# A change to a kernel

A Trainium2 kernel in raw Bass. Each change is traced through the code before it is run; then its result is given, and at the end why.

## The inputs

From the reference program:

~~~python
D_MODEL = 1024
BATCH = 1
SEQ = 256
DEPTH = 2
N_EVEN = (DEPTH + 1) // 2
N_ODD = DEPTH // 2
CHUNK = 64
CONV_K = 4
LN_EPS = 1e-5
NORM_EPS = 1e-6
RET_H = 4
RET_DK = D_MODEL // 8
RET_DV = D_MODEL // 4
ROPE_BASE = 10000.0
ML_H = 4
ML_DK = D_MODEL // 8
ML_DV = D_MODEL // 4
GLA_H = 4
GLA_DK = D_MODEL // 8
GLA_DV = D_MODEL // 4
GLA_RANK = 16
GLA_TAU = 16.0
SSD_HEADDIM = 64
SSD_DINNER = D_MODEL
SSD_H = SSD_DINNER // SSD_HEADDIM
SSD_GROUPS = 4
SSD_HPG = SSD_H // SSD_GROUPS
SSD_N = 128
N_EXPERTS = 16
N_EXPERT_GROUPS = 4
EXPERTS_PER_GROUP = N_EXPERTS // N_EXPERT_GROUPS
TOP_K = 2
GROUP_SCORE_TOPK = 2
D_FF = D_MODEL // 2
DEEPNORM_ALPHA = (2.0 * DEPTH) ** 0.25
DEEPNORM_BETA = (8.0 * DEPTH) ** -0.25
RET_SPLITS = (RET_H * RET_DK, RET_H * RET_DK, RET_H * RET_DV, RET_H * RET_DV)
ML_SPLITS = (ML_H * ML_DK, ML_H * ML_DK, ML_H * ML_DV, ML_H * ML_DV, ML_H, ML_H)
P_AB = sum(RET_SPLITS) + sum(ML_SPLITS)
MIX_AB = RET_H * RET_DV + ML_H * ML_DV
~~~

The reference program's inputs, by name, type and shape:

~~~text
x: float32 [1, 256, 1024]
positions: int32 [1, 256]
w_in_ab: float32 [1, 1024, 6152]
ret_norm_g: float32 [1, 1024]
ml_conv_w: float32 [1, 4, 1024]
ml_conv_b: float32 [1, 1024]
ml_b_i: float32 [1, 4]
ml_b_f: float32 [1, 4]
ml_norm_g: float32 [1, 1024]
w_out_ab: float32 [1, 2048, 1024]
w_in_cd: float32 [1, 1024, 6176]
gla_w_alpha: float32 [1, 16, 512]
gla_b_alpha: float32 [1, 512]
gla_norm_g: float32 [1, 1024]
ssd_conv_w: float32 [1, 4, 2048]
ssd_conv_b: float32 [1, 2048]
ssd_dt_bias: float32 [1, 16]
ssd_a_log: float32 [1, 16]
ssd_d: float32 [1, 16]
ssd_norm_g: float32 [1, 1024]
w_out_cd: float32 [1, 2048, 1024]
w_router: float32 [1024, 16]
b_router: float32 [16]
moe_w_gate: float32 [2, 16, 1024, 512]
moe_w_up: float32 [2, 16, 1024, 512]
moe_w_down: float32 [2, 16, 512, 1024]
ln_mix_g: float32 [2, 1024]
ln_mix_b: float32 [2, 1024]
ln_ffn_g: float32 [2, 1024]
ln_ffn_b: float32 [2, 1024]
~~~

## The kernel

This version passes the check below. Parts that the changes do not touch are left out, as marked.

~~~python
from contextlib import ExitStack
import numpy as np
import concourse.bass as bass
from concourse import mybir
F32 = mybir.dt.float32
I32 = mybir.dt.int32
ALU = mybir.AluOpType
ACT = mybir.ActivationFunctionType
AX = mybir.AxisListType
P = 128
SEQ = 256
TB = SEQ // P
D = 1024
KC = D // P
UNIT = 512
HEADS = 4
DK = 128
DV = 256
FF = 512
# ... lines 20 to 24 left out
GLA_RANK = 16
MIX = 2048
CAUSAL = SEQ + P
# ... lines 28 to 32 left out
GLA_BLOCK = 32
GLA_MID = 15
GLA_CAP = float(np.exp(35.0))
RING = 6
# ... lines 37 to 50 left out
C_ID, C_FREQ, C_CAP = 0, 128, 129
# ... lines 52 to 55 left out
C_ALL = C_RES + P
# ... lines 57 to 65 left out
    half = np.arange(P) % (DK // 2)
# ... lines 67 to 85 left out
MOE_UNITS = 3 * EXPERTS
ROWS_AB = dict(norm=0, conv_w=16, conv_b=48, ln_g=56, ln_b=64, n=72)
ROWS_CD = dict(norm=0, conv_w=16, conv_b=80, b_alpha=96, n=100)
def build(nc, a, out):
    with ExitStack() as ctx:
# ... lines 91 to 95 left out
        bank = [ctx.enter_context(nc.psum_tensor(f"bank{i}", [P, 512], F32)) for i in range(8)]
        ring = sb("ring", [P, RING, KC * UNIT])
        consts = sb("consts", [P, C_ALL])
        h = sb("h", [P, TB, D])
        hT = sb("hT", [P, KC, SEQ])
        feat = sb("feat", [P, 24, SEQ])
        tok = sb("tok", [P, 4, TB, D])
        yT = sb("yT", [P, MIX // P, SEQ])
# ... lines 104 to 106 left out
        cols_cd = sb("cols_cd", [P, ROWS_CD["n"]])
        tail_ab = sb("tail_ab", [P, KC, SLOTS])
        tail_cd = sb("tail_cd", [P, KC, SLOTS])
        w_alpha = sb("w_alpha", [GLA_RANK, HEADS * DK])
# ... lines 111 to 122 left out
        spare = sb("spare", [P, KC * FF // 2])
        ml_den = sb("ml_den", [P, 2, TB])
        prob = spare[:, 0:2 * CAUSAL].rearrange("p (r n) -> p r n", n=CAUSAL)
        gate_row = spare[0:16, 2 * CAUSAL:2 * CAUSAL + 5 * SEQ].rearrange("p (r n) -> p r n", n=SEQ)
# ... lines 127 to 159 left out
        by_chunk = lambda x, n: x.rearrange("p a t -> p (a t)").rearrange("p (k n) -> p k n", n=n)
        token_mix = [by_chunk(yT[:, r:r + 2, :], P) for r in (8, 10, 14, 12)]
# ... lines 162 to 174 stand in the diff
        xg = (feat[:, 0:8, :], hT)
        sil = flat(feat[:, 8:10, :])
        hid = flat(feat[:, 10:12, :])
# ... lines 178 to 202 left out
        ready = [sem(f"bank{i}_ready") for i in range(8)]
        stored = [sem(f"bank{i}_stored") for i in range(8)]
# ... lines 205 to 224 left out
        h_ready = sem("h_ready")
# ... lines 226 to 237 left out
        gate_ok = sem("gate_ok")
# ... lines 239 to 258 left out
        tokens_mixed = sem("tokens_mixed")
# ... lines 260 to 262 left out
        product_done = sem("product_done")
        first_copied = sem("first_copied")
        copied = sem("copied")
        combined = sem("combined")
        activated = sem("activated")
# ... lines 268 to 287 left out
            def claim(self, eng, i, b, k):
                if k:
                    eng.wait_ge(self.stored[b], i * MORE_USES[b] + k)
        uses = [0] * 8
        plan = {}
        fast = {}
        behind = {}
# ... lines 295 to 300 left out
        def fast_job(name):
            plan[name] = {b: uses[b] for b in range(4)}
            fast[name] = len(fast)
            for b in range(4):
                fast_uses[b] = len(fast)
        flip = [0]
        mores = [More(layer) for layer in range(2)]
        def pair_job(name):
            job(name, *((0, 1), (2, 3))[flip[0] % 2])
            flip[0] += 1
# ... lines 311 to 350 left out
        for hd in range(2):
            job(f"s_ret{hd}", 4 + hd % 2)
        job("fix", 5)
        for hd in range(2):
            job(f"y_ret{hd}", 6 + hd % 2)
        for hd in range(2, 4):
            job(f"s_ret{hd}", 4 + hd % 2)
        for hd in range(2, 4):
# ... lines 359 to 361 left out
        for hd in range(2):
            job(f"s_ml{hd}", 4 + hd % 2)
        for hd in range(2):
            job(f"y_ml{hd}", 6 + hd % 2)
        for hd in range(2, 4):
            job(f"s_ml{hd}", 4 + hd % 2)
        for hd in range(2, 4):
# ... lines 369 to 375 left out
        for n in range(2):
            pair_job(f"cd{n}")
        job("cd_sum", 4)
        job("alpha_in", 5)
# ... lines 380 to 403 stand in the diff
            job(f"y_ssd{g}", 6 + g % 2)
# ... lines 405 to 407 left out
        def first_of(name):
            return min(plan[name])
        def wait_ready(eng, name, b):
            eng.wait_ge(ready[b], plan[name][b] + 1)
        def wait_stored(eng, name, b):
            eng.wait_ge(stored[b], plan[name][b] + 1)
        def unit_no(layer, n):
            return layer * (LAYER_UNITS + MOE_UNITS) + n
# ... lines 416 to 418 left out
        def freed(n, half=1):
# ... lines 420 to 467 left out
        second_list = [
# ... lines 469 to 471 left out
            (w_alpha[:, :], a["gla_w_alpha"][0]),
            (ssd_par[:, 0:1], a["ssd_dt_bias"].rearrange("o n -> n o")),
# ... lines 474 to 480 stand in the diff
            return bank[part or (0, 3)[fast[name] % 2]][:, 0:SEQ]
# ... lines 482 to 484 left out
        def place(name, t, c):
# ... lines 486 to 499 stand in the diff
            def load(par, count):
                for dst, src in par:
                    sp.dma_start(dst, src).then_inc(count, 16)
            sp.dma_start(consts[:, 0:C_CAP], a["consts"][:, 0:C_CAP]).then_inc(ident_in, 16)
            for b in range(TB):
                sp.dma_start(h[:, b, :], a["x"][0, b * P:(b + 1) * P, :]).then_inc(x_in[b], 16)
            def stream(n, dst, src):
                if n >= RING:
                    sp.wait_ge(*freed(n - RING))
                half = dst.shape[1] // 2
                sp.dma_start(dst[:, 0:half, :], src[:, 0:half, :]).then_inc(ring_full[n % RING], 16)
# ... lines 511 to 513 left out
            for layer, (units, w_out) in enumerate(((AB_UNITS, "w_out_ab"), (CD_UNITS, "w_out_cd"))):
# ... lines 515 to 534 left out
                def stream_two(n, k, src, half, es=range(2)):
                    rows = slice(half * k // 2, (half + 1) * k // 2)
# ... lines 537 to 553 left out
                def stream_quarters():
                    n = n0 + 6
                    for q in range(4):
# ... lines 557 to 560 left out
                        rows = slice(2 * q, 2 * q + 2)
# ... lines 562 to 564 left out
                def fetch_early(j, half):
                    unit = src_of_early[j]
# ... lines 567 to 628 left out
        def _(pool):
# ... lines 630 to 634 left out
            def mix_weights(name):
                unit, w = fast[name], unit_weights(name)
                pool.wait_ge(weights_mixed, 3 * unit + 1)
                nc.gpsimd.tensor_tensor(w[:, 0:4, SEQ:], w[:, 0:4, SEQ:], w[:, 0:4, 0:SEQ], ALU.subtract) \
                    .then_inc(pool_mixed, 1)
# ... lines 640 to 643 left out
            for n, (g, b, l) in enumerate(lns):
# ... lines 645 to 647 left out
                elif n == 3:
                    wait_ready(pool, f"up1_{EARLY_PAIR // 2}{EARLY_PAIR % 2}", 3)
# ... lines 650 to 665 stand in the diff
            pool.wait_ge(ln_in, 128)
# ... lines 667 to 672 left out
        def _(pe):
# ... lines 674 to 682 stand in the diff
                for t in range(TB):
# ... lines 684 to 702 left out
            def feature_unit(name, n, columns, qs=range(2), lead=None):
# ... lines 704 to 717 left out
            def token_unit(name, n, ts=range(TB), ks=range(KC)):
                unit_in(n)
                w = ring[:, n % RING, :].rearrange("p (k n) -> p k n", k=KC)
                for t in ts:
                    b = list(plan[name])[t]
                    for k in ks:
                        if k == 0:
                            claim(name, b)
                        if t == 0 and k == KC // 2:
                            rest_in(n)
                        last = mm(bank[b][:, :], hT[:, k, t * P:(t + 1) * P], w[:, k, :], k == 0, k == KC - 1)
                        if k == KC - 1:
                            last.then_inc(ready[b], 1)
            def product(name, part, x, y, first):
# ... lines 732 to 745 left out
            def weight_block(n, kh, c):
                return ring[:, n % RING, :].rearrange("p (k n) -> p k n", k=KC)[:, 4 * kh:4 * kh + 4,
                                                                               c * SEQ:(c + 1) * SEQ]
            def first_product(name, n):
                b = (0, 3)[fast[name] % 2]
                if plan[name][b]:
                    pe.wait_ge(stored[b], plan[name][b])
                if fast[name] > 1:
                    pe.wait_ge(copied, 3 * (fast[name] - 1))
                unit_in(n)
                product(name, 0, token_block(0, 0), weight_block(n, 0, 0), True).then_inc(first_done, 1)
            def other_products(name, n, fill=None, gap=None):
                unit, sums = fast[name], mixes(name)
# ... lines 759 to 761 left out
                if unit:
                    pe.wait_ge(combined, 3 * unit - 2)
                product(name, 1, token_block(0, 1), weight_block(n, 1, 0), True).then_inc(product_done, 1)
# ... lines 765 to 786 stand in the diff
            plain = lambda w, k, m: w[:, k, m * P:(m + 1) * P]
            pairs = lambda w, k, m: w[:, k, (m // 2) * SEQ + m % 2:(m // 2 + 1) * SEQ:2]
            def weights_out(layer, u, t, ks=range(4), halves=range(2), done=False):
# ... lines 790 to 1234 left out
            def more_experts(layer, it, i):
                w = mores[layer]
                n0 = unit_no(layer, LAYER_UNITS)
                def weights(pair, j, k):
                    n = n0 + j
                    pe.wait_ge(w.full[n % RING], it * 32 + 16 * (pair + 1))
                    unit = ring[:, n % RING, :].rearrange("p (k n) -> p k n", k=k)
# ... lines 1242 to 1253 left out
                for pair in range(2):
                    rows = lambda k, e: slots_of(xg[0][:, k, :], pair, e)
# ... lines 1256 to 1309 left out
            def turned_half(k):
                if k % 4 == 0:
                    for t in range(TB):
                        wait_stored(pe, f"ffn_turn{t}", list(plan[f"ffn_turn{t}"])[k // 4])
            feature_unit("cd0", unit_no(1, 0), plain, lead=turned_half)
# ... lines 1315 to 1341 stand in the diff
                pe.wait_ge(kscale, hd + 1)
                mm(bank[b][:, P:SEQ], k_far[:, hd % 2, :], dec[:, hd, SEQ:])
                for i in range(SEQ // GLA_BLOCK):
                    j, c = i // 4, i * GLA_BLOCK
                    last = mm(bank[b][:, j * P + c:j * P + c + GLA_BLOCK], k_blocks[:, i, :],
                              feat[:, hd, c:c + GLA_BLOCK])
                last.then_inc(ready[b], 1)
            def y_gla(hd):
# ... lines 1350 to 1377 stand in the diff
            feature_unit("cd8", unit_no(1, 8), plain)
            for u in (6, 7):
                for bb in plan[f"cd{u}"]:
                    wait_stored(pe, f"cd{u}", bb)
# ... lines 1382 to 1389 left out
            def s_ssd(g):
                b = first_of(f"s_ssd{g}")
                claim(f"s_ssd{g}", b)
                if g == 0:
                    for u in (8, 9):
                        for bb in plan[f"cd{u}"]:
                            wait_stored(pe, f"cd{u}", bb)
                score_group(b, feat[:, 16 + g, :], feat[:, 20 + g, :], full).then_inc(ready[b], 1)
            def y_ssd(g):
# ... lines 1399 to 1418 left out
            def sq_ssd(g):
                b = first_of(f"sq_ssd{g}")
                claim(f"sq_ssd{g}", b)
                pe.wait_ge(sq_ready, 2 * g + 2)
# ... lines 1423 to 1438 stand in the diff
            weights_out(1, 1, 0)
            y_ssd(3)
# ... lines 1441 to 1464 left out
        def _(act):
# ... lines 1466 to 1472 left out
            def fn(o, i, f, **kw):
                return nc.scalar.activation(o, i, f, **kw)
# ... lines 1475 to 1481 left out
            def token_unit(name, f, ts=range(TB)):
                i, half = tok_sets[name]
                for t in ts:
                    b = list(plan[name])[t]
                    wait_ready(act, name, b)
                    fn(tok[:, i, t, half * 512:(half + 1) * 512], bank[b][:, :], f).then_inc(stored[b], 1)
            def first_copy(name):
                act.wait_ge(first_done, fast[name] + 1)
                if name == "ab8":
                    act.wait_ge(weights_mixed, 3 * fast["ab7"] + 3)
                fn(place(name, 0, 0), held_part(name, 0), ACT.Copy).then_inc(first_copied, 1)
            def sum_copy(name, *which):
                for i in which:
                    act.wait_ge(product_done, 5 * fast[name] + (2, 3, 4)[i])
                    fn(place(name, *((1, 0), (1, 1), (0, 1))[i]), held_part(name, 0), ACT.Copy).then_inc(copied, 1)
            def activate(name, f):
                i, half = tok_sets[name]
                for t in range(TB):
                    wait_unit(act, name, t)
                    x = tok[:, i, t, half * 512:(half + 1) * 512]
                    fn(x, x, f).then_inc(activated, 1)
# ... lines 1503 to 1522 left out
            def y_turns(layer, cols, parts):
                for n in parts:
                    b = list(plan[f"yturn{layer}_{n}"])[1]
                    wait_ready(act, f"yturn{layer}_{n}", b)
                    for k in range(2):
# ... lines 1528 to 1535 stand in the diff
                       scale=cols[:, w0 + tile0 + m:w0 + tile0 + m + 1],
                       bias=cols[:, b0 + tile0 + m:b0 + tile0 + m + 1]).then_inc(conv_first, 1)
                    act.wait_ge(conv_sum, n_done + m + 1)
                    ins = fn(feat[:, first + m, :], feat[:, first + m, :], ACT.Silu)
                    if m % 2:
                        ins.then_inc(stored[b], 1)
# ... lines 1542 to 1710 left out
            for t in range(TB):
                b = list(plan[f"ffn_turn{t}"])[1]
                wait_ready(act, f"ffn_turn{t}", b)
# ... lines 1714 to 1716 left out
                             scale=cols_ab[:, g:g + 1], bias=cols_ab[:, c:c + 1])
# ... lines 1718 to 1728 stand in the diff
            fn(flat(gtmp), flat(gtmp), ACT.Ln, bias=1.0).then_inc(gate_b, 1)
            def gla_head(hd):
                act.wait_ge(dec_arg, hd + 1)
                fn(dec[:, hd, 0:SEQ], dec[:, hd, 0:SEQ], ACT.Exp, scale=1.0 / GLA_TAU).then_inc(dec_done, 1)
                fn(dec[:, hd, SEQ:], bcum[:, hd, P:], ACT.Exp, scale=1.0 / GLA_TAU,
# ... lines 1734 to 1757 stand in the diff
            conv_unit("cd7", 12, cols_cd, ROWS_CD["conv_w"] + 48, ROWS_CD["conv_b"], 4, 12)
            y_turns(1, cols_cd, (0, 1))
            def ssd_exps(g):
                for r in range(4):
# ... lines 1762 to 1771 stand in the diff
                    fn(yT[:, KC + 2 * g + c, :], feat[:, KC + 2 * g + c, :], ACT.Square).then_inc(sq_ready, 1)
            def norm_rows(g):
# ... lines 1774 to 1780 left out
# ... lines 1781 to 1789 stand in the diff
# ... lines 1790 to 1799 left out
        def _(dve):
# ... lines 1801 to 1848 left out
# ... lines 1849 to 1865 stand in the diff
                    dve.wait_ge(product_done, 5 * unit - 2)
                V.tensor_tensor(sums[1], w[:, 4:8, SEQ:], w[:, 0:4, SEQ:], ALU.subtract).then_inc(weights_mixed, 1)
                dve.wait_ge(weights_mixed, 3 * unit + 1)
                V.tensor_tensor(sums[0], sums[1], w[:, 0:4, 0:SEQ], ALU.add).then_inc(weights_mixed, 1)
            def mix_last(name):
                unit, w, sums = fast[name], unit_weights(name), mixes(name)
                dve.wait_ge(product_done, 5 * unit + 1)
                dve.wait_ge(weights_mixed, 3 * unit + 2)
                V.tensor_tensor(w[:, 4:8, 0:SEQ], w[:, 4:8, 0:SEQ], sums[0], ALU.subtract).then_inc(weights_mixed, 1)
            def blend(name, *which):
                unit = fast[name]
                for i in which:
                    dve.wait_ge(product_done, 5 * unit + (1, 3, 5)[i])
                    if i == 0:
                        dve.wait_ge(first_copied, unit + 1)
                    else:
                        dve.wait_ge(copied, 3 * unit + (2 if i == 1 else 1))
                    o = place(name, *((0, 0), (1, 1), (1, 0))[i])
                    V.tensor_tensor(o, o, held_part(name, 1 if i == 0 else 2), ALU.add).then_inc(combined, 1)
# ... lines 1885 to 1902 left out
            for (dst, n), b in zip(((cols_ab, ROWS_AB["n"]), (cols_cd, ROWS_CD["n"])), plan["params"]):
                wait_ready(dve, "params", b)
# ... lines 1905 to 1914 stand in the diff
            G = gate_row[0:HEADS, :, :]
            link(V.tensor_scalar(G[:, 0, :], bank[b0][0:HEADS, SEQ:512], ml_bias[:, 1:2], None, ALU.add))
            V.tensor_scalar(G[:, 2, :], bank[b0][0:HEADS, 0:SEQ], ml_bias[:, 0:1], None, ALU.add) \
                .then_inc(stored[b0], 1)
# ... lines 1919 to 1934 left out
            b0 = first_of("gate_cols")
# ... lines 1936 to 1983 left out
            def logits_fixed():
                b0 = first_of("fix")
# ... lines 1986 to 2040 left out
            def raw_taps(first, raw0, ms, n_done):
                for i, m in enumerate(ms):
                    dve.wait_ge(conv_first, n_done + i + 1)
                    for back in (1, 2, 3):
                        o = feat[:, first + m, back:SEQ]
                        c = ROWS_AB["conv_w"] + (3 - back) * 8 + raw0 + m
# ... lines 2047 to 2054 stand in the diff
                        o = feat[:, first + m, back:SEQ]
                        c = w0 + (3 - back) * n_tiles + tile0 + m
                        ins = V.scalar_tensor_tensor(
                            out=o, in0=bank[b][:, (m % 2) * SEQ:(m % 2 + 1) * SEQ - back],
                            scalar=cols[:, c:c + 1], in1=o, op0=ALU.mult, op1=ALU.add)
                        link(ins) if back < 3 else ins.then_inc(conv_sum, 1)
# ... lines 2061 to 2333 left out
            def unit_norm(t):
                b = 4 + 2 * t
                V.tensor_scalar(h[:, t, 0:512], bank[b][:, :], mv[:, t, 0:1], rstd[:, t:t + 1],
                                ALU.subtract, ALU.mult).then_inc(stored[b], 1)
# ... lines 2338 to 2343 left out
            unit_norm(1)
# ... lines 2345 to 2350 stand in the diff
                    for b in plan[f"ffn_turn{t}"]:
                        wait_ready(dve, f"ffn_turn{t}", b)
# ... lines 2353 to 2355 left out
                    V.tensor_tensor(h[:, t, :], h[:, t, :], lnp[:, 1, :], ALU.add).then_inc(h_ready, 1)
# ... lines 2357 to 2362 stand in the diff
                                  bank[b][:, :]).then_inc(stored[b], 1)
# ... lines 2364 to 2367 left out
            wait_ready(dve, "alpha_in", 5)
            step(V.tensor_copy(G[:, 0, :], bank[5][0:16, 0:SEQ]))
            V.tensor_scalar(G[:, 4, :], bank[5][0:16, SEQ:], ssd_par[:, 0:1], None, ALU.add).then_inc(stored[5], 1)
# ... lines 2371 to 2376 stand in the diff
            link(V.tensor_scalar(G[:, 1, :], G[:, 2, :], ssd_par[:, 1:2], -1.0, ALU.mult, ALU.mult))
            V.tensor_tensor_scan(G[:, 3, :], ones_row[0:16, :], G[:, 1, :], 0.0, ALU.mult, ALU.add) \
                .then_inc(gate_ok, 1)
            for q, b in enumerate(plan["alpha"]):
                wait_ready(dve, "alpha", b)
                for hd in (2 * q, 2 * q + 1):
                    ins = V.tensor_scalar(bcum[:, hd, :], bank[b][:, (hd % 2) * SEQ:(hd % 2 + 1) * SEQ],
                                          cols_cd[:, ROWS_CD["b_alpha"] + hd:ROWS_CD["b_alpha"] + hd + 1], None,
                                          ALU.add)
# ... lines 2386 to 2396 stand in the diff
            V.tensor_scalar(route[:, 5, :, :], bank[b0][:, 32:64].rearrange("p (t n) -> p t n", t=TB), -1.0,
                            None, ALU.mult).then_inc(stored[b0], 1)
# ... lines 2399 to 2422 left out
            def p_gla(hd):
                b = first_of(f"s_gla{hd}")
                if hd > 1:
                    wait_ready(dve, f"y_gla{hd - 2}", first_of(f"y_gla{hd - 2}"))
                decayed(f"s_gla{hd}", b, hd, QK_SCALE, cmask, 0).then_inc(stored[b], 1)
# ... lines 2428 to 2433 left out
            def y_gla(hd):
                b = first_of(f"y_gla{hd}")
                wait_ready(dve, f"y_gla{hd}", b)
# ... lines 2437 to 2444 stand in the diff
                                                 op0=ALU.mult, op1=ALU.mult)
# ... lines 2446 to 2458 stand in the diff
            y_gla(3)
            taps("cd6", 8, cols_cd, cw, 16, 0, 8)
            taps("cd7", 12, cols_cd, cw, 16, 4, 12)
# ... lines 2462 to 2494 left out
            def ssd_gate(g):
                b = first_of(f"y_ssd{g}")
                wait_ready(dve, f"y_ssd{g}", b)
                for c in range(2):
                    x = feat[:, KC + 2 * g + c, :]
                    ins = V.scalar_tensor_tensor(out=x, in0=x, scalar=ssd_dc[:, 2 * g + c:2 * g + c + 1],
                                                 in1=bank[b][:, c * SEQ:(c + 1) * SEQ], op0=ALU.mult, op1=ALU.add)
# ... lines 2502 to 2509 stand in the diff
            def ssd_norm(g):
                dve.wait_ge(rms_ready, g + 1)
                dve.wait_ge(sq_arg, 2 * g + 2)
                for c in range(2):
                    k = KC + 2 * g + c
                    V.scalar_tensor_tensor(out=yT[:, k, :], in0=feat[:, k, :], scalar=cols_cd[:, k:k + 1],
                                           in1=inv_rms[:, g % 2, :], op0=ALU.mult, op1=ALU.mult).then_inc(y_cols, 1)
# ... lines 2517 to 2526 stand in the diff
            ssd_args(3)
# ... lines 2528 to 2568 left out
~~~

## The check

Each version is built for the chip and then run in the instruction-level simulator with its race detector on. The run must end, and the outputs must be finite and agree with the reference within bounds. A version can fail by a data race, a semaphore race, a deadlock, NaN or inf, wrong values, a read of memory that it has not written, or a refusal by the build. The simulator fills memory that was never written with NaN and refuses most reads of bytes that still belong to an earlier tile.

## Change 1, to the kernel above

~~~diff
--- before.py
+++ after.py
@@ -162,13 +162,14 @@
         weight_mix = [[by_chunk(x[:, 4 * i:4 * i + 4, :], SEQ) for i in range(2)]
                       for x in (rows_of(tok[:, 2, :, :]), feat[:, 0:8, :])]
         conv_raw = rows_of(tok[:, 3, :, :])
+        token_mix = (token_mix, [by_chunk(conv_raw[:, r:r + 2, :], P) for r in (0, 2, 4, 6)])
         dec = yT[:, 0:6, :].rearrange("p a t -> p (a t)").rearrange("p (r n) -> p r n", n=CAUSAL)
         by_head = lambda x: x.rearrange("p a t -> p (a t)").rearrange("p (r n) -> p r n", n=CAUSAL)
-        ssd_dec = (by_head(feat[:, 0:6, :]), tok[:, 1, :, :].rearrange("p a t -> p (a t)")[:, 0:4 * CAUSAL]
+        ssd_dec = (spare[:, 0:4 * CAUSAL].rearrange("p (r n) -> p r n", n=CAUSAL), tok[:, 1, :, :].rearrange("p a t -> p (a t)")[:, 0:4 * CAUSAL]
                    .rearrange("p (r n) -> p r n", n=CAUSAL))
         inv_rms = feat[:, 6:8, :]
         cum_rows = tok[:, 2, :, :].rearrange("p a t -> p (a t)").rearrange("p (r n) -> p r n", n=SEQ)
-        z_rows = tok[:, 3, :, :].rearrange("p a t -> p (a t)").rearrange("p (r n) -> p r n", n=SEQ)
+        z_rows = yT[:, 8:16, :]
         cum_out = nc.dram_tensor("cum_out", (SSD_HEADS, SEQ), F32, kind="Internal").ap()
         mlexp = feat[:, 16:22, :].rearrange("p a t -> p (a t)").rearrange("p (r n) -> p r n", n=CAUSAL)
         flat = lambda x: x.rearrange("p a t -> p (a t)")
@@ -380,24 +381,23 @@
         job("alpha", 6, 7)
         job("dt_cols", 4)
         for n in range(2, 6):
-            pair_job(f"cd{n}")
+            fast_job(f"cd{n}")
         for hd in range(2):
             job(f"s_gla{hd}", 4 + hd % 2)
-        pair_job("cd6")
         for hd in range(2):
             job(f"y_gla{hd}", 6 + hd % 2)
-        pair_job("cd7")
         for hd in range(2, 4):
             job(f"s_gla{hd}", 4 + hd % 2)
-        pair_job("cd8")
         for hd in range(2, 4):
             job(f"y_gla{hd}", 6 + hd % 2)
+        for n in range(6, 10):
+            pair_job(f"cd{n}")
         job("yturn1_0", 4, 5)
         job("yturn1_1", 6, 7)
         for n in range(4):
             job(f"xs_turn{n}", 4 + n)
-        for n in range(9, 12):
-            pair_job(f"cd{n}")
+        for n in range(10, 12):
+            fast_job(f"cd{n}")
         job("mix1", 0, 1, 2, 3)
         for g in range(GROUPS):
             job(f"s_ssd{g}", 4 + g % 2)
@@ -474,7 +474,11 @@
             (ssd_par[:, 1:2], a["ssd_a_log"].rearrange("o n -> n o")),
             (ssd_d[:, :], a["ssd_d"].to_broadcast([P, SSD_HEADS])),
         ]
-        LATE_UNITS = ("ab8", "ab9", "ab10", "ab11")
+        LATE_UNITS = ("ab8", "ab9", "ab10", "ab11", "cd10", "cd11")
+        def unit_of(name):
+            return unit_no(("ab", "cd").index(name[:2]), int(name[2:]))
+        def token_sums(name):
+            return token_mix[name[:2] == "cd"]
         def mixes(name):
             return weight_mix[name in LATE_UNITS]
         def fast_bank(name, part):
@@ -486,14 +490,14 @@
             if name in tok_sets:
                 i, half = tok_sets[name]
                 return tok[:, i, t, half * 512 + c * SEQ:half * 512 + (c + 1) * SEQ]
-            m = {"ab6": 0, "ab7": 4}[name] + 2 * c
-            return conv_raw[:, m:m + 2, t * P:(t + 1) * P]
+            m = {"ab6": 0, "ab7": 4, "cd10": 0, "cd11": 4}[name] + 2 * c
+            return (z_rows if name[:2] == "cd" else conv_raw)[:, m:m + 2, t * P:(t + 1) * P]
         def wait_unit(eng, name, t=None):
             eng.wait_ge(combined, 3 * fast[name] + (1 if t == 0 else 3))
             if t != 1:
                 eng.wait_ge(copied, 3 * fast[name] + 3)
         def unit_weights(name):
-            return ring[:, unit_no(0, int(name[2:])) % RING, :].rearrange("p (k n) -> p k n", k=KC)
+            return ring[:, unit_of(name) % RING, :].rearrange("p (k n) -> p k n", k=KC)
         block = ctx.enter_context(nc.Block())
         @block.sync
         def _(sp):
@@ -650,16 +654,21 @@
                 elif n == 0:
                     pool.wait_ge(y_done, 8)
                 else:
+                    mix_weights("cd2")
                     pool.wait_ge(gate_ok, 2)
                     pool.dma_start(cum_out, gate_row[0:SSD_HEADS, 3, :]).then_inc(cum_stored, 16)
+                    for unit in ("cd3", "cd4", "cd5"):
+                        mix_weights(unit)
                     pool.wait_ge(cum_stored, 16)
-                    pool.wait_ge(h_ready, 2 * TB)
+                    pool.wait_ge(product_done, 5 * fast["cd5"] + 5)
                     for half in range(2):
                         if half:
+                            mix_weights("cd10")
                             pool.wait_ge(cum_used, 1)
                         rows = cum_out[half * KC:(half + 1) * KC, :].rearrange("(o h) t -> o (h t)", o=1)
                         pool.dma_start(cum_rows.rearrange("p r n -> p (r n)"), rows.to_broadcast([P, KC * SEQ])) \
                             .then_inc(cum_in, 16)
+                    mix_weights("cd11")
                     pool.wait_ge(cum_used, 2)
                 pool.dma_start(lnp[:, 0, :], a[g][l:l + 1, :].to_broadcast([P, D])).then_inc(ln_in, 16)
                 pool.dma_start(lnp[:, 1, :], a[b][l:l + 1, :].to_broadcast([P, D])).then_inc(ln_in, 16)
@@ -674,9 +683,11 @@
             def claim(name, b):
                 if plan[name][b]:
                     pe.wait_ge(stored[b], plan[name][b])
-                if behind[name, b]:
-                    pe.wait_ge(combined, 3 * behind[name, b])
-                    pe.wait_ge(copied, 3 * behind[name, b])
+                units = behind[name, b]
+                if units and b in (1, 2):
+                    pe.wait_ge(combined, 3 * units - (2 if b == 1 else 0))
+                elif units:
+                    pe.wait_ge(copied, 3 * (units if (units - 1) % 2 == (b == 3) else units - 1))
             def mm(o, l, r, start=True, stop=True):
                 return nc.tensor.matmul(o, l, r, start=start, stop=stop)
             def turn_h(tag):
@@ -765,22 +776,22 @@
                 if fill:
                     fill()
                 pe.wait_ge(weights_mixed, 3 * unit + 2)
-                pe.wait_ge(tokens_mixed, 3)
+                pe.wait_ge(tokens_mixed, 4 * (name[:2] == "cd") + 3)
                 pe.wait_ge(first_copied, unit + 1)
-                product(name, 0, token_mix[1], sums[0], False).then_inc(product_done, 1)
+                product(name, 0, token_sums(name)[1], sums[0], False).then_inc(product_done, 1)
                 if plan[name][2]:
                     pe.wait_ge(stored[2], plan[name][2])
                 if unit:
                     pe.wait_ge(combined, 3 * unit)
-                product(name, 2, token_mix[2], sums[1], True)
+                product(name, 2, token_sums(name)[2], sums[1], True)
                 pe.wait_ge(copied, 3 * unit + 1)
                 pe.wait_ge(pool_mixed, 1 * (unit + 1))
-                product(name, 0, token_mix[0], weight_block(n, 0, 1), False).then_inc(product_done, 1)
+                product(name, 0, token_sums(name)[0], weight_block(n, 0, 1), False).then_inc(product_done, 1)
                 if gap:
                     gap()
                 pe.wait_ge(copied, 3 * unit + 2)
-                pe.wait_ge(tokens_mixed, 4)
-                product(name, 0, token_mix[3], weight_block(n, 1, 1), False).then_inc(product_done, 1)
+                pe.wait_ge(tokens_mixed, 4 * (name[:2] == "cd") + 4)
+                product(name, 0, token_sums(name)[3], weight_block(n, 1, 1), False).then_inc(product_done, 1)
                 pe.wait_ge(weights_mixed, 3 * unit + 3)
                 pe.wait_ge(combined, 3 * unit + 2)
                 product(name, 2, token_block(1, 1), weight_block(n, 1, 0), False).then_inc(product_done, 1)
@@ -1315,27 +1326,28 @@
             feature_unit("cd1", unit_no(1, 1), plain)
             pe.wait_ge(par_second, 16 * len(second_list))
             column_groups("cd_sum", tail_cd)
-            token_unit("cd2", unit_no(1, 2), (0,), range(0, 2))
+            first_product("cd2", unit_no(1, 2))
             fold_groups("alpha_in", "cd_sum", GLA_RANK)
-            token_unit("cd2", unit_no(1, 2), (0,), range(2, 4))
-            wait_stored(pe, "alpha_in", 5)
-            for q, b in enumerate(plan["alpha"]):
-                claim("alpha", b)
-                for hd in (2 * q, 2 * q + 1):
-                    last = mm(bank[b][:, (hd % 2) * SEQ:(hd % 2 + 1) * SEQ], w_alpha[:, hd * DK:(hd + 1) * DK],
-                              gate_row[0:16, 0, :])
-                last.then_inc(ready[b], 1)
-            token_unit("cd2", unit_no(1, 2), (0,), range(4, KC))
-            b0 = first_of("dt_cols")
-            claim("dt_cols", b0)
-            pe.wait_ge(gate_ok, 2)
-            for q, row in enumerate((2, 3)):
-                for t in range(TB):
-                    last = nc.tensor.transpose(bank[b0][:, (q * TB + t) * 16:(q * TB + t + 1) * 16],
-                                               gate_row[0:16, row, t * P:(t + 1) * P],
-                                               consts[0:16, C_ID:C_ID + 16])
-            last.then_inc(ready[b0], 1)
-            token_unit("cd2", unit_no(1, 2), (1,))
+            def alphas():
+                wait_stored(pe, "alpha_in", 5)
+                for q, b in enumerate(plan["alpha"]):
+                    claim("alpha", b)
+                    for hd in (2 * q, 2 * q + 1):
+                        last = mm(bank[b][:, (hd % 2) * SEQ:(hd % 2 + 1) * SEQ], w_alpha[:, hd * DK:(hd + 1) * DK],
+                                  gate_row[0:16, 0, :])
+                    last.then_inc(ready[b], 1)
+            def step_turns():
+                first_product("cd3", unit_no(1, 3))
+                b0 = first_of("dt_cols")
+                claim("dt_cols", b0)
+                pe.wait_ge(gate_ok, 2)
+                for q, row in enumerate((2, 3)):
+                    for t in range(TB):
+                        last = nc.tensor.transpose(bank[b0][:, (q * TB + t) * 16:(q * TB + t + 1) * 16],
+                                                   gate_row[0:16, row, t * P:(t + 1) * P],
+                                                   consts[0:16, C_ID:C_ID + 16])
+                last.then_inc(ready[b0], 1)
+            other_products("cd2", unit_no(1, 2), alphas, step_turns)
             def s_gla(hd):
                 b = first_of(f"s_gla{hd}")
                 claim(f"s_gla{hd}", b)
@@ -1350,28 +1362,24 @@
                 b = first_of(f"y_gla{hd}")
                 claim(f"y_gla{hd}", b)
                 wait_stored(pe, f"s_gla{hd}", first_of(f"s_gla{hd}"))
-                if hd == 0:
-                    for u in (2, 3):
-                        for bb in plan[f"cd{u}"]:
-                            wait_stored(pe, f"cd{u}", bb)
+                if hd % 2 == 0:
+                    wait_unit(pe, ("cd2", "cd3")[hd // 2])
                 values("", b, 0, lambda j: tok[:, 0, j, hd * DV:(hd + 1) * DV],
                        slots=prob[:, hd % 2, :]).then_inc(ready[b], 1)
-            token_unit("cd3", unit_no(1, 3), (0,))
-            s_gla(0)
-            token_unit("cd3", unit_no(1, 3), (1,))
-            s_gla(1)
-            y_gla(0)
-            token_unit("cd4", unit_no(1, 4), (0,))
-            y_gla(1)
-            token_unit("cd4", unit_no(1, 4), (1,))
-            s_gla(2)
-            token_unit("cd5", unit_no(1, 5), (0,))
+            def second_gla_unit():
+                first_product("cd4", unit_no(1, 4))
+                s_gla(0)
+            def third_gla_unit():
+                first_product("cd5", unit_no(1, 5))
+                s_gla(1)
+            other_products("cd3", unit_no(1, 3), None, second_gla_unit)
+            other_products("cd4", unit_no(1, 4), lambda: y_gla(0), third_gla_unit)
+            other_products("cd5", unit_no(1, 5), lambda: y_gla(1), lambda: s_gla(2))
+            feature_unit("cd6", unit_no(1, 6), plain, (0,))
+            s_gla(3)
             y_gla(2)
-            token_unit("cd5", unit_no(1, 5), (1,), range(KC // 2))
-            s_gla(3)
-            token_unit("cd5", unit_no(1, 5), (1,), range(KC // 2, KC))
+            feature_unit("cd6", unit_no(1, 6), plain, (1,))
             y_gla(3)
-            feature_unit("cd6", unit_no(1, 6), plain)
             feature_unit("cd7", unit_no(1, 7), plain)
             y_turn(1, 0)
             y_turn(1, 1)
@@ -1423,16 +1431,17 @@
                 for c in range(2):
                     last = mm(bank[b][:, 0:SEQ], all_ones, yT[:, KC + 2 * g + c, :], c == 0, c == 1)
                 last.then_inc(ready[b], 1)
-            feature_unit("cd10", unit_no(1, 10), plain, (0,))
-            s_ssd(0)
-            s_ssd(1)
-            feature_unit("cd10", unit_no(1, 10), plain, (1,))
-            y_ssd(0)
-            feature_unit("cd11", unit_no(1, 11), plain, (0,))
-            y_ssd(1)
-            s_ssd(2)
-            s_ssd(3)
-            feature_unit("cd11", unit_no(1, 11), plain, (1,))
+            first_product("cd10", unit_no(1, 10))
+            def first_ssd_scores():
+                first_product("cd11", unit_no(1, 11))
+                s_ssd(0)
+                s_ssd(1)
+            def last_ssd_scores():
+                y_ssd(1)
+                s_ssd(2)
+                s_ssd(3)
+            other_products("cd10", unit_no(1, 10), None, first_ssd_scores)
+            other_products("cd11", unit_no(1, 11), lambda: y_ssd(0), last_ssd_scores)
             turned(1, (0, 1))
             weights_out(1, 0, 0)
             y_ssd(2)
@@ -1528,8 +1537,8 @@
                         c = 4 * n + 2 + k
                         ins = fn(yT[:, c, :], bank[b][:, k * SEQ:(k + 1) * SEQ], ACT.Copy, scale=cols[:, c:c + 1])
                         step(ins) if k == 0 else ins.then_inc(stored[b], 1)
-            def conv_unit(name, first, cols, w0, b0, tile0, n_done):
-                for m in range(4):
+            def conv_unit(name, first, cols, w0, b0, tile0, n_done, ms=range(4)):
+                for m in ms:
                     b = list(plan[name])[m // 2]
                     wait_ready(act, name, b)
                     fn(feat[:, first + m, :], bank[b][:, (m % 2) * SEQ:(m % 2 + 1) * SEQ], ACT.Identity,
@@ -1718,11 +1727,13 @@
                 ins.then_inc(stored[b], 1)
             act.wait_ge(par_second, 16 * len(second_list))
             groups_out("cd_sum")
+            first_copy("cd2")
             act.wait_ge(gate_a, 3)
             step(fn(gate_row[0:16, 2, :], gate_row[0:16, 1, :], ACT.Exp, scale=-1.0))
             settle()
             step(fn(gate_row[0:16, 2, :], gate_row[0:16, 2, :], ACT.Ln, bias=1.0))
             fn(ssd_par[:, 1:2], ssd_par[:, 1:2], ACT.Exp).then_inc(gate_b, 1)
+            sum_copy("cd2", 0)
             act.wait_ge(gate_a, 4)
             step(fn(flat(gtmp), flat(gtmp), ACT.Exp, scale=-1.0))
             settle()
@@ -1734,24 +1745,44 @@
                    bias=edge[:, 1, hd:hd + 1]).then_inc(kexp, 1)
                 fn(k_far[:, hd % 2, :], bcum[:, hd, 0:P], ACT.Exp, scale=-1.0 / GLA_TAU,
                    bias=edge[:, 0, hd:hd + 1]).then_inc(kexp, 1)
-                if hd:
+            def gla_blocks(hd, half):
+                if hd and half == 0:
                     wait_ready(act, f"s_gla{hd - 1}", first_of(f"s_gla{hd - 1}"))
-                for i in range(SEQ // GLA_BLOCK):
+                for i in range(4 * half, 4 * half + 4):
                     s, k = i // 4 * P, 8 * hd + i
                     fn(k_blocks[:, i, :], bcum[:, hd, s:s + P], ACT.Exp, scale=-1.0 / GLA_TAU,
                        bias=gate_col[:, 0, :, :].rearrange("p a b -> p (a b)")[:, k:k + 1]).then_inc(kexp, 1)
+            sum_copy("cd2", 1)
+            first_copy("cd3")
             act.wait_ge(gate_a, 5)
             gla_head(0)
-            token_unit("cd2", ACT.Copy)
-            token_unit("cd3", ACT.Copy, (0,))
+            sum_copy("cd2", 2)
+            gla_blocks(0, 0)
+            sum_copy("cd3", 0)
+            gla_blocks(0, 1)
+            sum_copy("cd3", 1)
+            first_copy("cd4")
+            sum_copy("cd3", 2)
             gla_head(1)
-            token_unit("cd3", ACT.Copy, (1,))
+            gla_blocks(1, 0)
+            sum_copy("cd4", 0)
+            gla_blocks(1, 1)
+            sum_copy("cd4", 1)
+            first_copy("cd5")
+            sum_copy("cd4", 2)
             gla_head(2)
-            token_unit("cd4", ACT.Silu)
+            gla_blocks(2, 0)
+            sum_copy("cd5", 0)
+            gla_blocks(2, 1)
+            sum_copy("cd5", 1)
+            activate("cd4", ACT.Silu)
+            sum_copy("cd5", 2)
             root(1, mv[:, :, 1])
             root(1, mv[:, :, 1])
             gla_head(3)
-            token_unit("cd5", ACT.Silu)
+            gla_blocks(3, 0)
+            gla_blocks(3, 1)
+            activate("cd5", ACT.Silu)
             root(1, mv[:, :, 1])
             root(1, mv[:, :, 1])
             conv_unit("cd6", 8, cols_cd, ROWS_CD["conv_w"] + 48, ROWS_CD["conv_b"], 0, 8)
@@ -1762,10 +1793,10 @@
                     act.wait_ge(dec_arg, HEADS + 4 * g + r + 1)
                     fn(ssd_dec[g % 2][:, r, :], ssd_dec[g % 2][:, r, :], ACT.Exp).then_inc(dec_done, 1)
             def z_unit(name, first):
-                for q, b in enumerate(plan[name]):
-                    wait_ready(act, name, b)
-                    fn(z_rows[:, first + 2 * q:first + 2 * q + 2, :].rearrange("p r n -> p (r n)"), bank[b][:, :],
-                       ACT.Silu).then_inc(stored[b], 1)
+                for c in (1, 0):
+                    act.wait_ge(combined, 3 * fast[name] + (2 if c else 3))
+                    rows = flat(z_rows[:, first + 2 * c:first + 2 * c + 2, :])
+                    fn(rows, rows, ACT.Silu).then_inc(activated, 1)
             def squares(g):
                 for c in range(2):
                     act.wait_ge(sq_arg, 2 * g + c + 1)
@@ -1781,9 +1812,18 @@
                 fn(inv_rms[:, g % 2, :], inv_rms[:, g % 2, :], ACT.Exp, scale=-0.5).then_inc(rms_ready, 1)
             ssd_exps(0)
             conv_unit("cd8", 16, cols_cd, ROWS_CD["conv_w"] + 48, ROWS_CD["conv_b"], 8, 16)
-            conv_unit("cd9", 20, cols_cd, ROWS_CD["conv_w"] + 48, ROWS_CD["conv_b"], 12, 20)
+            conv_unit("cd9", 20, cols_cd, ROWS_CD["conv_w"] + 48, ROWS_CD["conv_b"], 12, 20, (0, 1))
+            first_copy("cd10")
+            conv_unit("cd9", 20, cols_cd, ROWS_CD["conv_w"] + 48, ROWS_CD["conv_b"], 12, 20, (2,))
+            sum_copy("cd10", 0)
+            conv_unit("cd9", 20, cols_cd, ROWS_CD["conv_w"] + 48, ROWS_CD["conv_b"], 12, 20, (3,))
+            sum_copy("cd10", 1)
+            first_copy("cd11")
+            sum_copy("cd10", 2)
             ssd_exps(1)
+            sum_copy("cd11", 0, 1)
             z_unit("cd10", 0)
+            sum_copy("cd11", 2)
             z_unit("cd11", 4)
             squares(0)
             squares(1)
@@ -1849,17 +1889,18 @@
             dve.wait_ge(trig_done, 2)
             step(V.tensor_scalar(trig[:, 1, 0:SEQ], trig[:, 0, SEQ:512], -1.0, None, ALU.mult))
             link(V.tensor_copy(trig[:, 1, SEQ:512], trig[:, 0, 0:SEQ]))
-            def mix_tokens(*which):
+            def mix_tokens(layer, *which):
+                before, token_sum = 4 * layer, token_mix[layer]
                 half = lambda t, kh: hT[:, 4 * kh:4 * kh + 4, t * P:(t + 1) * P]
-                terms = ((half(1, 0), half(1, 1), ALU.add, 0), (token_mix[0], half(0, 0), ALU.subtract, 1),
-                         (half(0, 0), half(1, 0), ALU.subtract, 0), (half(0, 1), token_mix[1], ALU.subtract, 3))
+                terms = ((half(1, 0), half(1, 1), ALU.add, 0), (token_sum[0], half(0, 0), ALU.subtract, 1),
+                         (half(0, 0), half(1, 0), ALU.subtract, 0), (half(0, 1), token_sum[1], ALU.subtract, 3))
                 for i in which:
                     x, y, op, done = terms[i]
-                    dve.wait_ge(tokens_mixed, done) if done else None
-                    V.tensor_tensor(token_mix[i], x, y, op).then_inc(tokens_mixed, 1)
+                    dve.wait_ge(tokens_mixed, before + done) if done else None
+                    V.tensor_tensor(token_sum[i], x, y, op).then_inc(tokens_mixed, 1)
             def mix_weights(name):
                 unit, w, sums = fast[name], unit_weights(name), mixes(name)
-                n = unit_no(0, int(name[2:]))
+                n = unit_of(name)
                 dve.wait_ge(ring_full[n % RING], landed(n))
                 dve.wait_ge(ring_rest[n % RING], landed(n))
                 if unit:
@@ -1905,10 +1946,10 @@
                 V.tensor_copy(dst[:, :], bank[b][:, 0:n]).then_inc(stored[b], 1)
             for n in range(2):
                 wait_stored(dve, f"x_turn{n}", list(plan[f"x_turn{n}"])[1])
-            mix_tokens(0, 2)
+            mix_tokens(0, 0, 2)
             rotate("ab1", 4, lambda: mix_weights("ab2"))
             dve.wait_ge(rot_ready, 4)
-            mix_tokens(1, 3)
+            mix_tokens(0, 1, 3)
             dve.wait_ge(par_late, 16 * (len(par_list) - PAR_FIRST))
             b0 = first_of("gates")
             wait_ready(dve, "gates", b0)
@@ -2047,8 +2088,8 @@
                         ins = V.scalar_tensor_tensor(out=o, in0=conv_raw[:, raw0 + m, 0:SEQ - back],
                                                      scalar=cols_ab[:, c:c + 1], in1=o, op0=ALU.mult, op1=ALU.add)
                         link(ins) if back < 3 else ins.then_inc(conv_sum, 1)
-            def taps(name, first, cols, w0, n_tiles, tile0, n_done):
-                for m in range(4):
+            def taps(name, first, cols, w0, n_tiles, tile0, n_done, ms=range(4)):
+                for m in ms:
                     b = list(plan[name])[m // 2]
                     dve.wait_ge(conv_first, n_done + m + 1)
                     for back in (1, 2, 3):
@@ -2345,6 +2386,10 @@
             hidden(0)
             hidden(1)
             scaled_router(1)
+            for t in range(TB):
+                for b in plan[f"ffn_turn{t}"]:
+                    wait_stored(dve, f"ffn_turn{t}", b)
+            mix_tokens(1, 0, 2, 1, 3)
             def gained():
                 dve.wait_ge(ln_in, 64)
                 for t in range(TB):
@@ -2357,6 +2402,8 @@
             for u, first in ((0, 0), (1, 4)):
                 if u:
                     gained()
+                    dve.wait_ge(h_ready, 2 * TB)
+                    mix_weights("cd2")
                 for q, b in enumerate(plan[f"cd{u}"]):
                     wait_ready(dve, f"cd{u}", b)
                     V.tensor_copy(feat[:, first + 2 * q:first + 2 * q + 2, :].rearrange("p k t -> p (k t)"),
@@ -2371,6 +2418,7 @@
             wait_stored(dve, "alpha_in", 5)
             V.scalar_tensor_tensor(out=G[:, 1, :], in0=G[:, 4, :], scalar=-1.0, in1=G[:, 4, :], op0=ALU.mult,
                                    op1=ALU.max).then_inc(gate_a, 1)
+            blend("cd2", 0)
             dve.wait_ge(gate_b, 2)
             link(V.scalar_tensor_tensor(out=G[:, 2, :], in0=G[:, 4, :], scalar=0.0, in1=G[:, 2, :],
                                         op0=ALU.max, op1=ALU.add))
@@ -2386,11 +2434,14 @@
                     ins.then_inc(stored[b], 1) if hd % 2 else step(ins)
                 wait_stored(dve, "alpha", b)
             V.scalar_tensor_tensor(out=gtmp, in0=bcum, scalar=-1.0, in1=bcum, op0=ALU.mult, op1=ALU.max).then_inc(gate_a, 1)
+            mix_last("cd2")
             dve.wait_ge(gate_b, 3)
             link(V.scalar_tensor_tensor(out=gtmp, in0=bcum, scalar=0.0, in1=gtmp, op0=ALU.min, op1=ALU.subtract))
             link(V.memset(dec[:, 0, 0:SEQ], 1.0))
             for hd in range(HEADS):
                 link(V.tensor_tensor_scan(bcum[:, hd, :], dec[:, 0, 0:SEQ], gtmp[:, hd, :], 0.0, ALU.mult, ALU.add))
+            blend("cd2", 1)
+            mix_weights("cd3")
             b0 = first_of("dt_cols")
             wait_ready(dve, "dt_cols", b0)
             link(V.tensor_copy(gate_col[:, 1, :, :], bank[b0][:, 0:32].rearrange("p (t n) -> p t n", t=TB)))
@@ -2437,8 +2488,7 @@
                 square_mean(lambda t: bank[b][:, t * DV:(t + 1) * DV])
                 wait_root()
                 cols = slice(hd * DV, (hd + 1) * DV)
-                for bb in plan["cd4" if hd < 2 else "cd5"]:
-                    wait_stored(dve, "cd4" if hd < 2 else "cd5", bb)
+                dve.wait_ge(activated, (5 if hd < 2 else 6) * TB)
                 for t in range(TB):
                     ins = V.scalar_tensor_tensor(out=tok[:, 1, t, cols], in0=bank[b][:, t * DV:(t + 1) * DV],
                                                  scalar=rstd[:, t:t + 1], in1=tok[:, 1, t, cols],
@@ -2446,13 +2496,28 @@
                     ins.then_inc(stored[b], 1) if t else step(ins)
             cw = ROWS_CD["conv_w"]
             gla_head(0)
+            blend("cd2", 2)
+            blend("cd3", 0)
+            mix_last("cd3")
+            blend("cd3", 1)
+            mix_weights("cd4")
             p_gla(0)
             gla_head(1)
+            blend("cd3", 2)
+            blend("cd4", 0)
+            mix_last("cd4")
+            blend("cd4", 1)
+            mix_weights("cd5")
             p_gla(1)
+            blend("cd4", 2)
             gla_head(2)
+            blend("cd5", 0)
+            mix_last("cd5")
+            blend("cd5", 1)
             y_gla(0)
+            p_gla(2)
             y_gla(1)
-            p_gla(2)
+            blend("cd5", 2)
             gla_head(3)
             p_gla(3)
             y_gla(2)
@@ -2502,8 +2567,7 @@
                     step(ins) if c == 0 else ins.then_inc(stored[b], 1)
                 wait_stored(dve, f"y_ssd{g}", b)
                 settle()
-                bz = list(plan[f"cd{10 + g // 2}"])[g % 2]
-                wait_stored(dve, f"cd{10 + g // 2}", bz)
+                dve.wait_ge(activated, 6 * TB + 2 * (g // 2) + 2 - g % 2)
                 for c in range(2):
                     x = feat[:, KC + 2 * g + c, :]
                     V.tensor_tensor(x, x, z_rows[:, 2 * g + c, :], ALU.mult).then_inc(sq_arg, 1)
@@ -2517,10 +2581,21 @@
             ssd_args(0)
             taps("cd8", 16, cols_cd, cw, 16, 8, 16)
             xs_by_dt()
+            mix_weights("cd10")
             ssd_args(1)
-            taps("cd9", 20, cols_cd, cw, 16, 12, 20)
+            taps("cd9", 20, cols_cd, cw, 16, 12, 20, (0, 1, 2))
+            blend("cd10", 0)
+            taps("cd9", 20, cols_cd, cw, 16, 12, 20, (3,))
+            mix_last("cd10")
+            blend("cd10", 1)
+            mix_weights("cd11")
             ssd_probs(0)
+            blend("cd10", 2)
             ssd_probs(1)
+            blend("cd11", 0)
+            mix_last("cd11")
+            blend("cd11", 1)
+            blend("cd11", 2)
             ssd_gate(0)
             ssd_args(2)
             ssd_gate(1)
~~~

### Trace

1. The diff in order, as facts.
- Views: `token_mix` gains a layer 1 copy in `conv_raw` (tok 3). `ssd_dec[0]` moves to `spare[:, 0:1536]`. `z_rows` moves to `yT[:, 8:16]`.
- Jobs: cd2 to cd5, cd10 and cd11 become `fast_job`; cd6 to cd9 stay pair jobs.
- Helpers: `LATE_UNITS`, `unit_of`, `token_sums`, `place`, `unit_weights`.
- Pool: `mix_weights` for six cd units, and the `cum_rows` load gated on `product_done`.
- PE: `claim` waits per bank; `tokens_mixed` offset by 4; token units become product sequences with fills and gaps.
- ACT: `conv_unit` gains `ms`; `first_copy`/`sum_copy` are interleaved; `gla_blocks` is split off; `z_unit` works in place on `z_rows`.
- DVE: `mix_tokens(layer)`, `mix_weights`, `mix_last`, `blend`, and waits on `activated`.

2. Is `ssd_dec[0]` in `spare` safe? It covers 0..1535. `prob` is 0..767 and `gate_row` starts at 768, so rows 0 to 2 are covered, while row 3 (1536..1791), which the `cum_out` DMA reads, is not. PE's last `prob` read is `y_gla(3)`, and DVE waits for its ready count before `ssd_args(0)`. Row 2's transposes are awaited through `dt_cols`. Closed on the printed lines.

3. Do the sums collide? cd2 to cd5 use tok 2. Pool waits for `5 * fast["cd5"] + 5` before writing `cum_rows`. PE waits for `weights_mixed` 3u+3 before that last product, so `mix_last("cd5")` is covered too. cd10 and cd11 use feat 0:8. `inv_rms` (feat 6:8) is written only after PE's `sq_ssd`, which follows cd11's products. Closed.

4. Token sums: layer 1 counts run 5, 6, 7, 8 in order 0, 2, 1, 3. Term 1 waits 5 and term 3 waits 7. PE waits 7 for sums 0 to 2 and 8 for sum 3. Those match.

5. `claim`: part 1 sits in bank 1 and is last read at combined 3u+1, which is `3 * units - 2`. Part 2 is in bank 2, last read at 3·units. Part 0 alternates between banks 0 and 3. With units = 14 and b = 0, index 13 is odd, so the wait is 3·13 = 39, the end of index 12 in bank 0. With b = 3 it is 42. Correct.

6. Deadlock in the GLA part? PE's P2 of cd3 needs `blend("cd2", 2)`, which follows DVE `gla_head(0)`. That may need ACT's `gla_blocks(0, 1)`, behind `sum_copy("cd3", 0)`, which needs only product_done 5u+2, issued before P2. No cycle there. cd4 has the same shape. For cd5, `y_gla(0)` needs the root after `sum_copy("cd5", 2)`, which needs 5u+4, behind `s_gla(2)`. That needs DVE `gla_head(2)`, already past. `s_gla(3)` comes after `y_gla(1)`, `p_gla(2)` and `blend("cd5", 2)`, none of which needs it. Closed.

7. Deadlock near cd10? If ab2 to ab11 are fast 0 to 9, cd10 is 14, in bank 0, and cd11 is 15, in bank 3. With cd9 in banks 2 and 3, first_product needs only cd8's bank. ACT goes conv 0, 1, `first_copy`, conv 2, `sum_copy` 0, conv 3. DVE's taps 0 to 2 precede `blend("cd10", 0)`. cd11's first product waits for bank 3, stored by conv 3, before ACT's `first_copy("cd11")`. This closes if `flip` is even at cd0; some pair jobs are left out, so the parity is not fully shown.

8. Pool: `mix_weights("cd10")` comes before waiting `cum_used` 1, and DVE mixes cd10 before `ssd_args(1)`. The half 1 load and cd11 follow. No cycle.

9. `activated` counts: four earlier units give 8, cd4 makes 10 and cd5 12, as `5 * TB` and `6 * TB` ask. z: c=1 first gives 13, c=0 gives 14. `ssd_gate(0)` waits 14 (rows 0, 1) and `ssd_gate(1)` waits 13 (rows 2, 3). Right.

10. Who orders the bytes that `z_unit` reads? It waits `combined, 3 * fast[name] + (2 if c else 3)` and then reads and writes `z_rows[:, first+2c : first+2c+2, :]`, both token blocks. For c=1 the blocks are place(0,1) and place(1,1). Block (1,1) is written by `sum_copy` 1 and `blend` 1 (combined 3u+2): covered. Block (0,1) is written only by ACT's `sum_copy(name, 2)`, whose completion is `copied` 3u+3. `blend` waits for copied 3u+2 or 3u+1, never 3u+3.

11. Does another chain cover it for cd10? ACT later runs `sum_copy("cd11", 0, 1)`. Its second copy waits for a product that PE issues after `copied, 3 * unit + 1` of cd11, a count above cd10's 3u+3. Thus cd10's block is ordered.

12. And for cd11? ACT issues `sum_copy("cd11", 2)` and directly `z_unit("cd11", 4)` with c=1. The copy writes `z_rows[:, 6:8, 0:128]`. The next instruction waits for combined 3u+2, which can already hold, since `blend("cd11", 1)` needs only product 3 and copied 3u+2. It then reads `z_rows[:, 6:8, :]`. No wait on copied 3u+3 stands between.

13. Is queue order enough? The Trainium skill's PSUM page calls ScalarE's queue strict FIFO, but its VectorE page reports stale same-engine reads after writes without a semaphore, including a ScalarE accumulator output used by the next operation. The kernel follows this: `wait_unit` adds `copied, 3 * fast[name] + 3` whenever block t=0 is involved, and the ACT gate chain puts `settle()` between dependent steps. `z_unit` uses, instead of `wait_unit`, a wait that lacks this part. The pair is a read after write with nothing ordering completion.

14. Weighing: the bank claims, spare overlap and traced chains close. The c=1 read of cd11's block (0,1) stays open on every schedule, since no semaphore edge exists. The forecast is a data race reported on `z_rows`, ahead of any value error. What remains uncertain is that a detector might accept same-engine order here, and that some aliases lie in omitted lines.

Verdict before the run: it fails with a data race (chance of passing: 27 in 100).

### Result

The version failed with a data race.

~~~text
RaceCondition: Single-core race (core 0)
READ(yT) without proper synchronization with prior op WRITE(yT) which is Activation instruction #344, but this READ is only synchronized with Activation instructions through #341.
Prior Instruction I-5580 : ACT Activation wait:S[product_done]>=79 out=[dt.float32@yT_set+3584:[[4096, 128], [256, 2], [1, 128]]] in=[dt.float32@bank3_set:[[512, 128], [1, 256]], 0, 1, 0] func=ActivationFunctionType.Copy  update:S[copied]++1
Current Instruction I-5582 : ACT Activation wait:S[combined]>=47 out=[dt.float32@yT_set+3584:[[4096, 128], [1, 512]]] in=[dt.float32@yT_set+3584:[[4096, 128], [1, 512]], 0, 1, 0] func=ActivationFunctionType.Silu  update:S[activated]++1
~~~

## Trying a fix

Steps 10, 12 and 13 found this fault. `product_done` 79 is 5 * 15 + 4, the copy by `sum_copy("cd11", 2)`; `combined` 47 is 3 * 15 + 2, the c=1 Silu in `z_unit`. The repair must supply `copied` 3 * 15 + 3 = 48 before that read, as `wait_unit` does.

~~~diff
--- before.py
+++ after.py
@@ -1796,4 +1796,5 @@
                 for c in (1, 0):
                     act.wait_ge(combined, 3 * fast[name] + (2 if c else 3))
+                    act.wait_ge(copied, 3 * fast[name] + 3)
                     rows = flat(z_rows[:, first + 2 * c:first + 2 * c + 2, :])
                     fn(rows, rows, ACT.Silu).then_inc(activated, 1)
~~~

The third copy raises `copied` to 48 on completion, so the Silu over both token blocks is ordered after it. That copy is issued earlier on ACT, so the wait adds no cycle. For cd10 the wait for 45 follows two cd11 copies already issued, as `activate("cd4", ACT.Silu)` does with cd5 copies. What remains is a fault in the later SSD tail, where users of `spare` and `yT` stand partly in left-out lines; passing is more likely than not. Chance of passing: 73 in 100.

The patched version passed the check.

The run confirms that the wait for `copied` 48 closes the reported race and that no second fault was hidden behind it in the simulator; the patched version was not run on a chip. The patch cures the fault. Only cd11's c=1 pass needs the new wait: cd10's copy was already ordered, and the c=0 pass reads only blocks (0,0) and (1,0), whose last writers are `blend` calls that `combined` 3u+3 covers. It gives up no part of the change, and the printed lines show no other place to mend.

## Why change 1 failed

Queue order on ACT does not stand for completion; the message, which reports two ACT instructions, settles that for the check. Before the change `z_unit` read PSUM after `wait_ready` and wrote `z_rows` once, so no ACT copy came before its read.

Harm on a chip is unclear: the Trainium skill's VectorE page measures stale same-engine reads, on ScalarE only for an accumulator output used as the next `scale`. This plain tensor pair was not run there.

The trace in hindsight. The forecast was right, and step 12 decided it. Step 11's claim for cd10 also holds: `sum_copy` 1 of cd11 needs product 5·15+3 = 78, issued after `copied` 46, above cd10's 45. Step 7 took the fast indices from omitted lines; the message bears out index 15 and its bank 3. Its `flip` parity, step 3's place of `sq_ssd`, step 2's aliases and step 9's four earlier units rested partly on omitted lines. Step 14's doubt whether the detector accepts queue order is settled: it does not. The patched version keeps the same jobs and order and passes in the simulator, so the deadlock doubt of step 7 closes there.

To carry over. When an activation is changed to work in place on a buffer filled by several copies and blends, check for each block that the wait covers its last writer, even when that writer is the preceding instruction on the same engine.
